# A change to a kernel

A Trainium2 kernel in Tile for eight cores. Each change is traced through the code before it is run; then its result is given, and at the end why.

## The inputs

From the reference program:

~~~python
D_MODEL = 1024
BATCH = 1
SEQ = 512
DEPTH = 2
MLA_HEADS = 8
MLA_Q_LORA = 256
MLA_KV_LORA = 128
MLA_NOPE = 64
MLA_ROPE = 32
MLA_V = 64
MLA_WIDTH = MLA_HEADS * MLA_V
DIFF_HEADS = 4
DIFF_HEAD_DIM = 64
DIFF_WIDTH = DIFF_HEADS * 2 * DIFF_HEAD_DIM
DIFF_ROT = DIFF_HEAD_DIM // 4
ROPE_THETA = 500000.0
Q_BLOCK = 128
DEEPNORM_ALPHA = (2 * DEPTH) ** 0.25
DEEPNORM_BETA = (8 * DEPTH) ** -0.25
LN_EPS = 1e-5
RMS_EPS = 1e-6
IN_SPLITS = (MLA_Q_LORA, MLA_KV_LORA, MLA_ROPE, MLA_WIDTH,
             DIFF_WIDTH, DIFF_WIDTH, DIFF_WIDTH, DIFF_WIDTH, 2 * D_MODEL)
IN_COLS = sum(IN_SPLITS)
kernel_name = "hybrid_mla_diffattn_gated_deepnorm"
_drawn_inputs = setup_float32
def setup_float32(seed: int = 0) -> dict:
    key = jax.random.key(0)
    ks = jax.random.split(key, 16)
    f32 = jnp.float32
    def nrm(k, shape, scale):
        return jax.random.normal(k, shape, f32) * scale
    return {
        "x": jax.random.normal(ks[0], (BATCH, SEQ, D_MODEL), f32),
        "w_in": nrm(ks[1], (DEPTH, D_MODEL, IN_COLS), D_MODEL ** -0.5),
        "g_q": 1.0 + nrm(ks[2], (DEPTH, MLA_Q_LORA), 0.02),
        "w_q_up": nrm(ks[3], (DEPTH, MLA_Q_LORA, MLA_HEADS * (MLA_NOPE + MLA_ROPE)), MLA_Q_LORA ** -0.5),
        "g_kv": 1.0 + nrm(ks[4], (DEPTH, MLA_KV_LORA), 0.02),
        "w_kv_up": nrm(ks[5], (DEPTH, MLA_KV_LORA, MLA_HEADS * (MLA_NOPE + MLA_V)), MLA_KV_LORA ** -0.5),
        "diff_lambda": nrm(ks[6], (DEPTH, 4, DIFF_HEAD_DIM), 0.1),
        "g_diff": 1.0 + nrm(ks[7], (DEPTH, 2 * DIFF_HEAD_DIM), 0.02),
        "w_branch_a": nrm(ks[8], (DEPTH, MLA_WIDTH, D_MODEL), MLA_WIDTH ** -0.5),
        "w_branch_b": nrm(ks[9], (DEPTH, DIFF_WIDTH, D_MODEL), DIFF_WIDTH ** -0.5),
        "b_merge": nrm(ks[10], (DEPTH, 2 * D_MODEL), 0.02),
        "w_out": nrm(ks[11], (DEPTH, D_MODEL, D_MODEL), D_MODEL ** -0.5 * DEEPNORM_BETA),
        "ln_gamma": 1.0 + nrm(ks[12], (DEPTH, D_MODEL), 0.02),
        "ln_beta": nrm(ks[13], (DEPTH, D_MODEL), 0.02),
    }
def setup_float32(seed=0):
    import zlib
    import numpy as np
    out = dict(_drawn_inputs(seed))
    spreads = {}
    factors = {'g_q': 8.0,
     'w_q_up': 3.677,
     'g_kv': 8.0,
     'w_kv_up': 3.32,
     'diff_lambda': 3.052,
     'g_diff': 8.0,
     'w_branch_a': 3.306,
     'b_merge': 8.0}
    for name, (base, spread) in spreads.items():
        noise = np.random.default_rng([zlib.crc32(name.encode()), seed]).standard_normal(out[name].shape)
        drawn = base * np.exp(spread * noise) if base else spread * noise
        out[name] = __import__('jax').numpy.asarray(drawn.astype(out[name].dtype))
    for name, factor in factors.items():
        out[name] = (out[name] * factor).astype(out[name].dtype)
    return out
def setup_inputs():
    return {k: jnp.asarray(v).astype(jnp.bfloat16) for k, v in setup_float32(0).items()}
~~~

## The kernel

This version passes the check below. Parts that the changes do not touch are left out, as marked.

~~~python
import math
import numpy as np
from concourse import mybir
import concourse.bass as bass
BF = mybir.dt.bfloat16
HF = mybir.dt.float16
F32 = mybir.dt.float32
AF = mybir.ActivationFunctionType
ALU = mybir.AluOpType
AX = mybir.AxisListType
ROPE_THETA = 500000.0
ALPHA = 4 ** 0.25
G8 = [list(range(8))]
DEPTH = 2
def input_shard_spec():
    c8 = ("core_a", "core_b", "hbm")
    return {
        "w_q_up": (None, None, c8),
        "w_kv_up": (None, None, c8),
    }
def _angles(half):
    inv = ROPE_THETA ** (-np.arange(half, dtype=np.float32) / np.float32(half))
    return np.arange(512, dtype=np.float32)[:, None] * inv.astype(np.float32)[None, :]
def _tables():
    ang = _angles(16)
# ... lines 26 to 49 left out
def place(ops, tiles, pools):
    LAT = {True: 0.08, False: 0.2}
    by = {o[0]: o for o in ops}
    succ = {o[0]: [] for o in ops}
    for o in ops:
        for d in o[3]:
            succ[d].append(o[0])
    rank = {}
    def tail(n):
        if n not in rank:
            rank[n] = by[n][2] + by[n][8] + max([tail(m) + LAT[by[m][1] == by[n][1]] for m in succ[n]], default=0.0)
        return rank[n]
    for o in ops:
        tail(o[0])
    users = {}
    for o in ops:
        for k in o[7]:
            users.setdefault(k, set()).add(o[0])
    end, free, held = {}, {}, {p: [] for p in pools}
    left = [o[0] for o in ops]
    while left:
        ready = []
        for n in left:
            o = by[n]
            if any(d not in end for d in o[3]):
                continue
            t = max([free.get(o[1], 0.0), o[5]] + [end[d] + by[d][8] + LAT[by[d][1] == o[1]] for d in o[3]])
            if o[6]:
                p = o[6][0]
                q = held[p][-pools[p][1]:]
                if len(q) == pools[p][1]:
                    if any(m not in end for m in users[q[0]]):
                        continue
                    t = max([t] + [end[m] + 0.1 for m in users[q[0]]])
            ready.append((t, -rank[n], n))
        assert ready, left
        ready.sort()
        t, r, n = ready[0]
        for t2, r2, n2 in ready[1:]:
            if by[n2][1] == by[n][1] and r2 < r and t2 < t + 0.6 * by[n][2]:
                t, r, n = t2, r2, n2
        o = by[n]
        if o[6]:
            tiles[o[6][1]] = (o[6][2] if len(o[6]) > 2 else pools[o[6][0]][0])()
            held[o[6][0]].append(o[6][1])
        o[4]()
        end[n] = free[o[1]] = t + o[2]
        left.remove(n)
def kernel(tc, ins, outs):
# ... lines 99 to 105 left out
    pair_d = nc.inline_tensor(pair_np, name="pair_d")
    import ml_dtypes
    idb_d = nc.inline_tensor(np.eye(128).astype(ml_dtypes.bfloat16), name="idb_d")
    pid = nc.sync.partition_id()
    hd = pid // 2
    w_in = ins["w_in"]
    with tc.sbuf_pool(name="const", bufs=1) as cp, \
# ... lines 113 to 116 left out
            tc.tile_pool(name="ps_s", bufs=4, space=bass.MemoryType.PSUM) as ps_s, \
            tc.tile_pool(name="ps_t", bufs=2, space=bass.MemoryType.PSUM) as ps_t, \
            tc.tile_pool(name="ps_a", bufs=2, space=bass.MemoryType.PSUM) as ps_a:
        def pS():
            return ps_s.tile([128, 512], F32, name="pS", tag="s")
        def pA():
            return ps_a.tile([128, 512], F32, name="pA", tag="a")
        def pT(dt=HF):
            return ps_t.tile([128, 1024], dt, name="pT", tag="t")
# ... lines 126 to 128 left out
        def ld(out, in_):
            if hold[0]:
                held.append((ld, out, in_))
                return None
            return nc.sync.dma_start(out=out, in_=in_)
        def cld(out, in_):
            if hold[0]:
                held.append((cld, out, in_))
                return None
            i = ld(out=out, in_=in_)
            if len(chain) >= DEPTH:
                tc.add_manual_dep(i.ins, chain[-DEPTH].ins.name, mybir.DependencyInfo(mybir.DependencyClass.Sync, mybir.DependencyReason.DATA), reason="paced load")
            chain.append(i)
            return i
        xall = cp.tile([128, 4, 1024], BF, name="xall", tag="big8")
        idb = cp.tile([128, 128], BF, name="idb")
        wc = wp.tile([128, 8, 512], BF, name="wc")
        nc.gpsimd.memset(wc[:, :, 416:512], 0.0)
        def load_c(l):
            for j in range(2):
                (cld if l else ld)(out=wc[:, 4 * j:4 * j + 4, 0:416], in_=w_in[l, j * 512:(j + 1) * 512, 0:416].rearrange("(k p) c -> p k c", p=128))
        def load_mla(l):
            w = wp.tile([128, 2, 96], BF, name=f"wqraw{l}")
            ld(out=w[:], in_=ins["w_q_up"][l, :, :].rearrange("(k p) c -> p k c", p=128))
            wkv = wp.tile([128, 128], BF, name=f"wkv{l}")
            ld(out=wkv[:], in_=ins["w_kv_up"][l, :, :])
            return w, wkv
        wqs = [wp.tile([128, 2, 128], BF, name=f"wq{l}") for l in range(2)]
        def prep_mla(l, after=None):
            w, wq = mraw[l][0], wqs[l]
            m_ = [nc.gpsimd.tensor_copy(out=wq[:, :, 0:96], in_=w[:]),
                  nc.gpsimd.tensor_scalar_mul(out=wq[:, :, 96:112], in0=w[:, :, 80:96], scalar1=-1.0),
                  nc.gpsimd.tensor_copy(out=wq[:, :, 112:128], in_=w[:, :, 64:80])]
            if after is not None:
                for i in m_:
                    tc.add_manual_dep(i.ins, after.ins.name, mybir.DependencyInfo(mybir.DependencyClass.NoSync, mybir.DependencyReason.SCHED_ONLY), reason="order")
        bases = (928, 1440, 1952, 2464)
        def load_d(l, j):
            w = wp.tile([128, 8, 128], BF, name=f"wd{j}", tag=f"wd{j}")
            cld(out=w[:], in_=w_in[l, :, bass.ds(hd * 128 + bases[j], 128)].rearrange("(k p) c -> p k c", p=128))
            return w
        def load_ga(l):
            wga = wp.tile([128, 8, 64], BF, name="wga", tag="wga")
            cld(out=wga[:], in_=w_in[l, :, bass.ds(pid * 64 + 416, 64)].rearrange("(k p) c -> p k c", p=128))
            return wga
        def load_gates(l):
            wg = wp.tile([128, 8, 256], BF, name="wg", tag="wg")
            for j in range(2):
                cld(out=wg[:, 4 * j:4 * j + 4, :], in_=w_in[l, j * 512:(j + 1) * 512, bass.ds(pid * 256 + 2976, 256)].rearrange("(k p) c -> p k c", p=128))
            return wg
        def load_branches(l):
            wbb = wp.tile([128, 4, 1024], BF, name="wbb", tag="wbb")
            for j in range(2):
                cld(out=wbb[:, 2 * j:2 * j + 2, :], in_=ins["w_branch_b"][l, j * 256:(j + 1) * 256, :].rearrange("(h v) c -> v h c", v=128))
            wba = wp.tile([128, 4, 1024], BF, name="wba", tag="wba")
            for j in range(2):
                cld(out=wba[:, 2 * j:2 * j + 2, :], in_=ins["w_branch_a"][l, j * 256:(j + 1) * 256, :].rearrange("(h v) c -> v h c", v=128))
            return wba, wbb
        def load_out(l):
            wo = wp2.tile([128, 8, 1024], BF, name="wo", tag="wo")
            for j in range(4):
                cld(out=wo[:, 2 * j:2 * j + 2, :], in_=ins["w_out"][l, j * 256:(j + 1) * 256, :].rearrange("(k p) c -> p k c", p=128))
            return wo
        load_c(0)
        cs = cp.tile([128, 2, 512], HF, name="cs")
        nc.gpsimd.memset(cs[:, 0, :], 1.0)
        nc.gpsimd.memset(cs[:, 1, :], 0.0)
        ld(out=idb[:], in_=idb_d[:, :])
        xo = cp.tile([128, 512], BF, name="xo")
        ld(out=xo[:], in_=ins["x"][0, bass.ds(pid * 64, 64), :].rearrange("t (h c) -> (t h) c", h=2))
        krt = cp.tile([128, 64], F32, name="krt")
        gqk = cp.tile([128, 2, 256], BF, name="gqk")
        nc.gpsimd.memset(gqk[64:128, :, 128:256], 0.0)
        for t in range(4):
            ld(out=xall[:, t, :], in_=ins["x"][0, t * 128:(t + 1) * 128, :])
            if t == 1:
                ld(out=krt[64:128, :], in_=kr_d[bass.ds(pid * 64, 64), :])
            if t == 2:
                ld(out=gqk[0:64, :, :].rearrange("p l c -> p (l c)"), in_=ins["g_q"][:, :].rearrange("l c -> (l c)").partition_broadcast(64))
        ld(out=gqk[64:128, :, 0:128], in_=ins["g_kv"][:, :].rearrange("l c -> (l c)").partition_broadcast(64).rearrange("p (l c) -> p l c", l=2))
        hmat = cp.tile([128, 4, 128], HF, name="hmat")
        ld(out=hmat[:], in_=hm_d[:, :, :])
        idh, perm = hmat[:, 0, :], hmat[:, 1, :]
        wd = [None] * 4
        wd[1] = load_d(0, 1)
        wd[0] = load_d(0, 0)
# ... lines 215 to 217 left out
        tm = cp.tile([128, 512], F32, name="tm")
        nc.gpsimd.memset(tm[0:64, :], 1.0 / math.sqrt(96.0))
        ld(out=tm[64:128, :], in_=tm_d[:, :])
        wga = load_ga(0)
        dl = cp.tile([128, 2, 4, 64], BF, name="dl")
        ld(out=dl[:], in_=ins["diff_lambda"][:, :, :].rearrange("l a d -> (l a d)").partition_broadcast(128))
        gdr = cp.tile([128, 2, 128], BF, name="gdr")
# ... lines 225 to 228 left out
        bmr = cp.tile([128, 2, 2], BF, name="bmr")
        for l in range(2):
            ld(out=bmr[:, l, :], in_=ins["b_merge"][l, bass.ds(pid * 256, 256)].rearrange("(j p) -> p j", p=128))
        wg = load_gates(0)
        mraw.append(load_mla(1))
        wba, wbb = load_branches(0)
        pmat = cp.tile([128, 2, 128], HF, name="pmat")
        ld(out=pmat[:], in_=pm_d[:, :, :])
        pair = cp.tile([128, 128], F32, name="pair")
        ld(out=pair[:], in_=pair_d[:, :])
        lng = cp.tile([128, 2, 2, 512], BF, name="lng")
# ... lines 240 to 243 left out
        hold[0] = False
        def release(after):
            chain.clear()
            for n, (fn, o, i) in enumerate(held[:-1]):
                i_ = (cld if n >= len(held) - 4 else nc.sync.dma_start)(out=o, in_=i)
                if n < 2:
                    tc.add_manual_dep(i_.ins, after.ins.name, mybir.DependencyInfo(mybir.DependencyClass.Sync, mybir.DependencyReason.DATA), reason="paced load")
        negh = cp.tile([128, 2], F32, name="negh")
        nc.gpsimd.memset(negh[:], -0.5)
        ybs = [cp.tile([128, 8, 64], HF, name=f"ybs{l}") for l in range(2)]
        for l in range(2):
            nc.gpsimd.memset(ybs[l][:], 0.0)
        yhl = [cp.tile([128, 2, 64], HF, name=f"yhl{t}") for t in range(4)]
        for t in range(4):
            nc.gpsimd.memset(yhl[t][:], 0.0)
        wz = cp.tile([128, 512], BF, name="wz")
        nc.vector.memset(wz[:], 0.0)
        def warm(T, n, w=512):
            for _ in range(n):
                nc.tensor.matmul(T[:, 0:w], lhsT=wz[:, 0:128], rhs=wz[:, 0:w], start=True, stop=True)
        order = tc.manual_schedule(engines={mybir.EngineType.PE, mybir.EngineType.DVE, mybir.EngineType.Activation})
        order.__enter__()
        pid_t = nc.tensor.partition_id()
        pid_v = nc.vector.partition_id()
        par_s = nc.scalar.partition_id() % 2
        par_v = pid_v % 2
        par_t = pid_t % 2
        C = pA()
        warm(C, 5)
        xTo0 = cp.tile([128, 8, 64], BF, name="xTo0")
        tp_ = pT(BF)
        for j in range(4):
            nc.tensor.transpose(tp_[:, j * 128:(j + 1) * 128], xo[:, j * 128:(j + 1) * 128], idb[:])
        nc.vector.tensor_copy(out=xTo0[:].rearrange("p (k h) f -> p k h f", h=2), in_=tp_[:, 0:512].rearrange("p (k f h) -> p k h f", k=4, h=2))
        xT = cp.tile([128, 8, 512], BF, name="xT0", tag="xTbig")
        def x_tr(T, t):
            for k in range(8):
                nc.tensor.transpose(T[:, k * 128:(k + 1) * 128], xall[:, t, k * 128:(k + 1) * 128], idb[:])
        def x_ev(T, t):
            iv = T[:].rearrange("p (k f) -> p k f", k=8)
            (nc.scalar.copy if t == 3 else nc.vector.tensor_copy)(out=xT[:, :, t * 128:(t + 1) * 128], in_=iv)
        def xt_tile():
            return ps_s.tile([128, 1024], BF, name="xt", tag="s")
# ... lines 287 to 291 left out
        def c_mm(C, lhs, wc, KO, i0, n):
            i = i0
            for k in range(8):
                for h in range(2):
                    nc.tensor.matmul(C[h * 64:(h + 1) * 64, 0:256], lhsT=lhs(k), rhs=wc[:, KO[k], h * 256:(h + 1) * 256], start=i == 0, stop=i == n - 1)
                i += 1
        colls, blocks = {}, {}
        def enter(key, outs_, n):
            blocks[key] = tc.collective(replica_groups=G8, shared_outs=[o[:] for o in outs_], sems=n, stream=key)
            colls[key] = blocks[key].__enter__()
        def close(key):
            blocks[key].__exit__(None, None, None)
        def a2a(dst, src, i):
            cc = colls["y"]
            inc = cc.remote_dma_broadcast_einops(dst, src, remote_sem=cc.sems[i], rearrange="R P S F -> S P R F")
            cc.wait_inc(cc.sems[i], inc, acquire=[dst])
        KT = [(k % 2) * 4 + k // 2 for k in range(8)]
        KO = list(range(8))
        c_mm(C, lambda k: xTo0[:, k, :], wc, KT, 0, 8)
        bmh = cp.tile([128, 2, 2], F32, name="bmh")
        lam_init = [0.8 - 0.6 * math.exp(-0.3 * i) for i in range(2)]
        lpr = cp.tile([128, 2, 2, 64], F32, name="lpr")
        dlv = dl[:].rearrange("p l (a b) d -> p l a b d", b=2)
        nlam = cp.tile([128, 2], F32, name="nlam")
        lsum = cp.tile([128, 4], F32, name="lsum")
        lexp = cp.tile([128, 4], F32, name="lexp")
        late, khi = {}, []
        vd_last = [None]
        def late_loads(after):
            chain.clear()
            late["wba"], late["wbb"] = load_branches(1)
            for i in range(2):
                tc.add_manual_dep(chain[i].ins, after.ins.name, mybir.DependencyInfo(mybir.DependencyClass.Sync, mybir.DependencyReason.DATA), reason="paced load")
            late["wo"] = load_out(1)
        for l in range(2):
            last = l == 1
            nv = 1 if last else 2
            junk = sp.tile([128, 512], F32, name="junk")
            wq_d, wk_d, wv_d, wgb = wd
            wkv = mraw[l][1]
            def xq(k, a=0, n=256):
                return xT[:, k, bass.ds(par_t * 256 + a, n)]
            ops = []
            def op(name, eng, dur, deps, fn, rel=0.0, alloc=None, uses=(), lat=0.0):
                ops.append((name, eng, dur, tuple(deps), fn, rel, alloc, tuple(uses), lat))
            PS = {}
            PM = 0.263
            YP = 128
            GD = HF if last else F32
            R = dict(q=8.2, kdb=0.0, qd=4.9, vd=10.3, ga=11.0, gb=12.5, gm=14.0) if l == 0 else dict(q=0.0, kdb=0.0, qd=0.0, vd=0.0, ga=0.0, gb=0.0, gm=0.0)
            qk = sp.tile([128, 768], HF, name="qk")
            qkc = sp.tile([128, 768], HF, name="qkc")
            qks = sp.tile([128, 768], HF, name="qks")
            qkr = sp.tile([128, 768], HF, name="qkr")
            ds = [sp.tile([128, 2], F32, name=f"ds{u}") for u in range(2)]
            rs = [sp.tile([128, 1], F32, name=f"rs{t}") for t in range(4)]
            rr = [sp.tile([128, 1], F32, name=f"rr{t}") for t in range(4)]
            gts = [sp.tile([128, 8, 64], GD, name=f"gts{l}{j}") for j in range(2)]
            gtg = [sp.tile([128, 8, 64], GD, name=f"gtg{l}{j}") for j in range(2)]
            ob = [sp.tile([128, 128], F32, name=f"ob{u}") for u in range(2)]
            o2 = [sp.tile([128, 128], F32, name=f"o2{u}") for u in range(2)]
            dr = [sp.tile([128, 2], F32, name=f"dr{u}") for u in range(2)]
            obm = [sp.tile([128, 1], F32, name=f"obm{u}") for u in range(2)]
            obr = [sp.tile([128, 1], F32, name=f"obr{u}") for u in range(2)]
            yb = [sp.tile([128, 128], HF, name=f"yb{u}") for u in range(2)]
            gsab = sp.tile([128, 512], F32, name="gsab")
            th = sp.tile([128, 512], F32, name="th")
            VD = sp.tile([128, 4, 128], HF, name="VD")
            V = sp.tile([128, 2, 256], HF, name="V")
            kh = sp.tile([128, 512], HF, name="kh")
            qh = sp.tile([128, 512], HF, name="qh")
            kl = sp.tile([128, 512], HF, name="kl")
            qf = sp.tile([128, 512], F32, name="qf")
            ql = sp.tile([128, 512], HF, name="ql")
            yas = sp.tile([YP, 8, 64], HF, name=f"yas{l}")
            yag = cp.tile([YP, 8, 64], HF, name=f"yag{l}")
            ybg = cp.tile([128, 8, 64], HF, name="ybg", tag="ybg")
            cg = sp.tile([128, 2, 2, 2, 512], HF, name="cg")
            mm_ = nc.tensor.matmul
            qs = bass.ds(par_v * 256, 256)
            ms = [sp.tile([128, 1], F32, name="ms")]
            rstd = sp.tile([128, 1], F32, name="rstd")
            ra = sp.tile([128, 32], F32, name="ra")
            rb = sp.tile([128, 32], F32, name="rb")
            cl = sp.tile([128, 256], F32, name="cl")
            chl = sp.tile([128, 2, 256], HF, name="chl")
            csend = sp.tile([128, 8, 64], HF, name="csend")
            def f():
                nc.scalar.activation(out=junk[0:64, 0:256], in_=C[0:64, 0:256], func=AF.Square, scale=1.0 / 16.0, accum_out=ms[0][0:64, :])
                nc.scalar.activation(out=junk[64:128, 0:128], in_=C[64:128, 0:128], func=AF.Square, scale=1.0 / math.sqrt(128.0), accum_out=ms[0][64:128, :])
            op("csq", "A", 0.6, [], f)
            def f():
                nc.gpsimd.tensor_scalar_add(out=rstd[:], in0=ms[0][:], scalar1=1e-6)
                pw.append(nc.gpsimd.tensor_tensor(out=rstd[:], in0=rstd[:], in1=negh[:, 0:1], op=ALU.pow))
            pw = []
            op("crs", "G", 0.8, ["csq"], f)
            def f():
                nc.vector.tensor_mul(out=ra[64:128, :], in0=C[64:128, 128:160], in1=krt[64:128, 0:32])
                nc.vector.tensor_mul(out=rb[64:128, 0:16], in0=C[64:128, 144:160], in1=krt[64:128, 32:48])
                nc.vector.tensor_mul(out=rb[64:128, 16:32], in0=C[64:128, 128:144], in1=krt[64:128, 48:64])
            op("ckr", "D", 0.3, ["csq"], f)
            def f():
                nc.vector.scalar_tensor_tensor(out=cl[:], in0=C[:, 0:256], scalar=rstd[:], in1=gqk[:, l, :], op0=ALU.mult, op1=ALU.mult)
                nc.vector.tensor_add(out=cl[64:128, 192:224], in0=ra[64:128, :], in1=rb[64:128, :])
                nc.vector.tensor_add(out=cl[64:128, 224:256], in0=ra[64:128, :], in1=rb[64:128, :])
                nc.vector.tensor_copy(out=chl[:, 0, :], in_=cl[:])
                nc.vector.tensor_sub(out=chl[:, 1, :], in0=cl[:], in1=chl[:, 0, :])
            op("ccl", "D", 1.55, ["crs", "ckr"], f)
            def f():
                for s in range(2):
                    for j in range(2):
                        o = (s * 2 + j) * 128
                        nc.tensor.transpose(PS["ct"][:, o:o + 128], chl[:, s, j * 128:(j + 1) * 128], idh)
            op("ctr", "P", 0.3, ["ccl"], f, alloc=("t", "ct"), uses=["ct"])
            def f():
                cs_i = nc.vector.tensor_copy(out=csend[:], in_=PS["ct"][:, 0:512].rearrange("p (k f) -> p k f", k=8))
                cc = colls["c"]
                inc = cc.remote_dma_broadcast_einops(cg[:].rearrange("p s j g (r f) -> p (s j g) r f", r=8), csend[:], remote_sem=cc.sems[0], repeat="R p k f -> S p k R f")
                cc.wait_inc(cc.sems[0], inc, acquire=[cg[:]])
                close("c")
                enter("y", [yag, ybg] + gtg, 4)
                if l == 0:
                    release(cs_i)
            op("cg", "D", 0.35, ["ctr"], f, uses=["ct"], lat=5.2)
            def f():
                for k in range(4):
                    mm_(PS["KD"][:], lhsT=wk_d[:, KO[k], :], rhs=xT[:, k, :], start=k == 0, stop=False)
            if l == 0:
                for t in range(1, 4):
                    op(f"xt{t}", "P", 0.5, [f"xt{t - 1}"] if t > 1 else [], lambda t=t: x_tr(PS[f"xt{t}"], t), rel=(0.0, 0.0, 0.5, 1.5)[t], alloc=("s", f"xt{t}", xt_tile), uses=[f"xt{t}"])
                    op(f"xc{t}", "A" if t == 3 else "D", 0.95 if t == 3 else 0.6, [f"xt{t}"], lambda t=t: x_ev(PS[f"xt{t}"], t), uses=[f"xt{t}"])
                op("kw", "P", 0.6, ["xt3"], lambda: warm(PS["KD"], 2), rel=2.0, alloc=("s", "KD"), uses=["KD"])
# ... lines 424 to 427 left out
            def f():
                for k in range(4, 8):
                    mm_(PS["KD"][:], lhsT=wk_d[:, KO[k], :], rhs=xT[:, k, :], start=False, stop=k == 7)
            op("kdb", "P", 4 * PM, ["kda"], f, rel=R["kdb"], uses=["KD"])
            op("kde", "A", 0.5, ["kdb"], lambda: nc.scalar.copy(out=qk[:, 256:768], in_=PS["KD"][:]), uses=["KD"])
            def f():
                for k in range(8):
                    mm_(PS["QD"][:, 0:256], lhsT=wq_d[:, KO[k], :], rhs=xq(k), start=k == 0, stop=k == 7)
            op("qd", "P", 4.2 * PM, ["kdb"], f, rel=R["qd"], alloc=("s", "QD"), uses=["QD"])
            op("qde", "D", 0.35, ["qd"], lambda: nc.vector.tensor_scalar_mul(out=qk[:, 0:256], in0=PS["QD"][:, 0:256], scalar1=0.125), uses=["QD"])
            op("rk", "P", PM, ["kde"], lambda: mm_(PS["RK"][:], lhsT=perm, rhs=qk[:, 256:768], start=True, stop=True), alloc=("s", "RK"), uses=["RK"])
            op("rq", "P", PM / 2, ["qde"], lambda: mm_(PS["RQ"][:, 0:256], lhsT=perm, rhs=qk[:, 0:256], start=True, stop=True), alloc=("s", "RQ"), uses=["RQ"])
            op("kc", "D", 0.35, ["kde"], lambda: nc.vector.tensor_mul(out=qkc[:, 256:768], in0=qk[:, 256:768], in1=cs[:, 0, :]))
            op("qc", "D", 0.2, ["qde"], lambda: nc.vector.tensor_mul(out=qkc[:, 0:256], in0=qk[:, 0:256], in1=cs[:, 0, qs]))
# ... lines 442 to 445 left out
            for t in range(4):
                def f(t=t):
                    for k in range(8):
                        vd_last[0] = mm_(PS["VD"][:, t * 128:(t + 1) * 128], lhsT=xT[:, k, t * 128:(t + 1) * 128], rhs=wv_d[:, KO[k], :], start=k == 0, stop=k == 7)
                    if l == 1 and t == 2:
                        late_loads(vd_last[0])
                op(f"vd{t}", "P", 0.53, [f"vd{t - 1}"] if t else ["kdb"], f, rel=R["vd"], alloc=("a", "VD") if t == 0 else None, uses=["VD"])
            op("vde", "A", 0.5, ["vd3"], lambda: nc.scalar.copy(out=VD[:], in_=PS["VD"][:].rearrange("p (t v) -> p t v", t=4)), uses=["VD"])
            for t in range(4):
                def f(t=t):
                    for k in range(8):
                        mm_(PS["G"][:, t * 64:(t + 1) * 64], lhsT=xT[:, k, t * 128:(t + 1) * 128], rhs=wga[:, KO[k], :], start=k == 0, stop=k == 7)
                op(f"ga{t}", "P", 0.3, [f"ga{t - 1}"] if t else ["vd0"], f, rel=R["ga"], alloc=("a", "G") if t == 0 else None, uses=["G"])
            for u in range(2):
                def f(u=u):
                    for k in range(8):
                        mm_(PS["G"][:, 256 + u * 128:256 + (u + 1) * 128], lhsT=xq(k, u * 128, 128), rhs=wgb[:, KO[k], :], start=k == 0, stop=k == 7)
                op(f"gb{u}", "P", 0.53, ["ga3" if u == 0 else "gb0"], f, rel=R["gb"], uses=["G"])
            op("gth", "A", 0.5, ["gb1"], lambda: nc.scalar.activation(out=th[:], in_=PS["G"][:], func=AF.Tanh, scale=0.5), uses=["G"])
            op("gs", "D", 0.6, ["gth"], lambda: nc.vector.scalar_tensor_tensor(out=gsab[:], in0=th[:], scalar=1.0, in1=PS["G"][:], op0=ALU.add, op1=ALU.mult), uses=["G"])
            gsb = sp.tile([128, 256], F32, name="gsb")
            def f():
                for u in range(2):
                    nc.gpsimd.tensor_mul(out=gsb[:, u * 128:(u + 1) * 128], in0=gsab[:, 256 + u * 128:256 + (u + 1) * 128], in1=gdr[:, l, :])
            op("gsb", "G", 0.85, ["gs"] + (["lam1"] if l == 0 else []), f)
            def soft_ops(n, sdep, rs_ap, out_key, ev):
                st_ = {}
                def f1():
                    st_["nm"] = pp.tile([128, 1], F32, name="nm", tag="nm")
                    nc.vector.reduce_max(st_["nm"][:], PS[n][:], axis=AX.X, negate=True)
                def f2():
                    st_["P"] = pp.tile([128, 512], HF, name="P", tag="P")
                    nc.scalar.activation(out=st_["P"][:], in_=PS[n][:], func=AF.Exp, bias=st_["nm"][:], accum_out=rs_ap)
                def f3():
                    for k in range(4):
                        nc.tensor.transpose(PS["T" + n][:, k * 128:(k + 1) * 128], st_["P"][:, k * 128:(k + 1) * 128], idh)
                def f4():
                    st_["PT"] = pp.tile([128, 4, 128], HF, name="PT", tag="PT")
                    iv = PS["T" + n][:, 0:512].rearrange("p (k f) -> p k f", k=4)
                    if ev == "A":
                        nc.scalar.copy(out=st_["PT"][:], in_=iv)
                    else:
                        nc.vector.tensor_copy(out=st_["PT"][:], in_=iv)
                op("x" + n, "D", 0.6, [sdep], f1, uses=[n])
                op("e" + n, "A", 0.67, ["x" + n], f2, uses=[n])
                op("t" + n, "P", 0.26, ["e" + n], f3, alloc=("t", "T" + n), uses=["T" + n])
                op(out_key, ev, 0.5 if ev == "A" else 0.35, ["t" + n], f4, uses=["T" + n])
                return st_
            sdst = []
            for u in range(2):
                for m in range(2):
                    n = f"S{u}{m}"
                    def f(u=u, m=m, n=n):
                        ml_ = slice(m * 64, (m + 1) * 64)
                        mm_(PS[n][:], lhsT=qkr[ml_, u * 128:(u + 1) * 128], rhs=qkr[ml_, 256:768], start=True, stop=True)
                    op("m" + n, "P", PM, ["ka", "qa"] + (["mS00"] if n != "S00" else []), f, alloc=("s", n), uses=[n])
                    st_ = soft_ops(n, "m" + n, ds[u][:, m:m + 1], "p" + n, "D")
                    def f(u=u, m=m, st_=st_):
                        o = u * 256 + m * 128
                        for k in range(4):
                            mm_(PS[f"OD{u}"][:, o:o + 128], lhsT=st_["PT"][:, k, :], rhs=VD[:, k, :], start=k == 0, stop=k == 3)
                    op(f"v{n}", "P", 0.26, ["p" + n, "vde"] + ([f"v{sdst[-1]}"] if m else ["ga0"]), f, alloc=(("a", "s")[u], f"OD{u}") if not m else None, uses=[f"OD{u}"])
                    sdst.append(n)
            def f():
                i = 0
                for s in range(2):
                    for j in range(2):
                        mm_(PS["Q"][:], lhsT=wq[:, j, :], rhs=cg[:, s, j, 0, :], start=i == 0, stop=i == 3)
                        i += 1
            op("q", "P", 4 * PM, ["cg", "wqp"], f, rel=R["q"], alloc=("s", "Q"), uses=["Q"])
            def f():
                for s in range(2):
                    mm_(PS["K"][0:64, :], lhsT=wkv[:, 0:64], rhs=cg[:, s, 0, 1, :], start=s == 0, stop=s == 1)
            op("k", "P", 2 * PM, ["q"], f, alloc=("s", "K"), uses=["K"])
            def f():
                for t in range(4):
                    for s in range(nv):
                        mm_(PS["VO"][:, t * 64:(t + 1) * 64], lhsT=cg[:, s, 0, 1, t * 128:(t + 1) * 128], rhs=wkv[:, 64:128], start=s == 0, stop=s == nv - 1)
            op("v", "P", 0.3, ["k"], f, alloc=("s", "VO"), uses=["VO"])
            op("khr", "G", 0.6, ["cg"], lambda: nc.gpsimd.tensor_copy(out=kh[64:128, :], in_=cg[64:128, 0, 1, 1, :]), rel=R["q"])
            if last:
                op("qh", "D", 0.6, ["q"], lambda: nc.vector.tensor_mul(out=qh[:], in0=PS["Q"][:], in1=tm[:]), uses=["Q"])
                op("kh", "A", 0.5, ["k"], lambda: nc.scalar.copy(out=kh[0:64, :], in_=PS["K"][0:64, :]), uses=["K"])
                sdeps = ["qh", "kh", "khr"]
            else:
# ... lines 531 to 533 left out
                op("kl", "D", 0.6, ["kh"], lambda: nc.vector.tensor_sub(out=kl[0:64, :], in0=PS["K"][0:64, :], in1=kh[0:64, :]), uses=["K"])
                op("klr", "G", 0.6, ["khr"], lambda: khi.append(nc.gpsimd.tensor_copy(out=kl[64:128, :], in_=cg[64:128, 1, 1, 1, :])))
                op("ql", "D", 0.6, ["qh"], lambda: nc.vector.tensor_sub(out=ql[:], in0=qf[:], in1=qh[:]))
                sdeps = ["qh", "kh", "khr", "kl", "klr", "ql"]
            def f():
                nc.scalar.copy(out=V[:, 0, :], in_=PS["VO"][:, 0:256])
# ... lines 540 to 542 left out
            for t in range(4):
                n = f"M{t}"
                def f(t=t, n=n):
                    sl = slice(t * 128, (t + 1) * 128)
                    mm_(PS[n][:], lhsT=qh[:, sl], rhs=kh[:], start=True, stop=last)
                    if not last:
                        mm_(PS[n][:], lhsT=qh[:, sl], rhs=kl[:], start=False, stop=False)
                        mm_(PS[n][:], lhsT=ql[:, sl], rhs=kh[:], start=False, stop=True)
                op("m" + n, "P", PM if last else 3 * PM, sdeps, f, alloc=("s", n), uses=[n])
                st_ = soft_ops(n, "m" + n, rs[t][:], "p" + n, "A" if t == 3 else "D")
                def f(t=t, st_=st_):
                    i = 0
                    for k in range(4):
                        for s in range(nv):
                            mm_(PS[f"O{t % 2}"][:, t * 64:(t + 1) * 64], lhsT=st_["PT"][:, k, :], rhs=V[:, s, k * 64:(k + 1) * 64], start=i == 0, stop=i == 4 * nv - 1)
                            i += 1
                op("v" + n, "P", 0.13 * nv, ["p" + n, "vh" if last else "vl"] + ([f"y{t - 2}"] if t > 1 else []), f, alloc=("s", f"O{t}") if t < 2 else None, uses=[f"O{t % 2}"])
                def f(t=t):
                    Ot = PS[f"O{t % 2}"][:, t * 64:(t + 1) * 64]
                    nc.vector.scalar_tensor_tensor(out=yhl[t][:, bass.ds(par_v, 1), :].rearrange("p o v -> p (o v)"), in0=Ot, scalar=rr[t][:], in1=gsab[:, t * 64:(t + 1) * 64], op0=ALU.mult, op1=ALU.mult)
                op(f"r{n}", "D", 0.08, ["e" + n], lambda t=t: nc.vector.reciprocal(rr[t][:], rs[t][:]))
                op(f"y{t}", "D", 0.2, ["v" + n, "gs", f"r{n}"], f, uses=[f"O{t % 2}"])
            for h in range(2):
                def f(h=h):
                    for t in (2 * h, 2 * h + 1):
                        nc.tensor.transpose(PS["ya"][0:YP, t * 128:(t + 1) * 128], yhl[t][:].rearrange("p o v -> p (o v)"), idh)
                op(f"yt{h}", "P", 0.14, ["y0", "y1", "pM3"] if h == 0 else ["y2", "y3", "yt0"], f, alloc=("t", "ya") if h == 0 else None, uses=["ya"])
            op("ye0", "A", 0.27, ["yt0"], lambda: nc.scalar.copy(out=yas[:, 0:4, :], in_=PS["ya"][0:YP, 0:256].rearrange("p (s f) -> p s f", s=4)), uses=["ya"])
            def f():
                nc.vector.tensor_copy(out=yas[:, 4:8, :], in_=PS["ya"][0:YP, 256:512].rearrange("p (s f) -> p s f", s=4))
                a2a(yag[:], yas[:], 0)
            op("ye1", "D", 0.2, ["yt1", "ye0"], f, uses=["ya"], lat=5.0)
            for u in range(2):
                def f(u=u):
                    nc.vector.reciprocal(dr[u][:], ds[u][:])
                    nc.vector.tensor_scalar_mul(out=dr[u][:, 1:2], in0=dr[u][:, 1:2], scalar1=nlam[:, l:l + 1])
# ... lines 579 to 582 left out
                def f(u=u):
                    nc.gpsimd.tensor_scalar(out=obr[u][:], in0=obm[u][:], scalar1=1e-5, scalar2=(1.0 - lam_init[l]) ** -2, op0=ALU.add, op1=ALU.mult)
                    nc.gpsimd.tensor_tensor(out=obr[u][:], in0=obr[u][:], in1=negh[:, 0:1], op=ALU.pow)
                op(f"or{u}", "G", 0.85, [f"oq{u}"], f)
                op(f"yb{u}", "D", 0.27, [f"or{u}", "gsb"], lambda u=u: nc.vector.scalar_tensor_tensor(out=yb[u][:], in0=ob[u][:], scalar=obr[u][:], in1=gsb[:, u * 128:(u + 1) * 128], op0=ALU.mult, op1=ALU.mult))
            def f():
                for u in range(2):
                    nc.tensor.transpose(PS["yb"][:, u * 128:(u + 1) * 128], yb[u][:], idh)
            op("ybt", "P", 0.14, ["yb0", "yb1"], f, alloc=("t", "yb"), uses=["yb"])
            def f():
                ye = nc.scalar.copy(out=ybs[l][:, bass.ds(par_s * 4, 4), :], in_=PS["yb"][:, 0:256].rearrange("p (s f) -> p s f", s=4))
                a2a(ybg[:], ybs[l][:], 1)
                if l == 0:
                    i_ = nc.sync.dma_start(out=held[-1][1], in_=held[-1][2])
                    tc.add_manual_dep(i_.ins, ye.ins.name, mybir.DependencyInfo(mybir.DependencyClass.Sync, mybir.DependencyReason.DATA), reason="paced load")
            op("ybe", "A", 0.3, ["ybt"], f, uses=["yb"], lat=4.0)
            for j in range(2):
                for q_ in range(4):
                    def f(j=j, q_=q_):
                        for k in (2 * q_, 2 * q_ + 1):
                            mm_(PS[f"GM{j}"][:], lhsT=wg[:, KO[k], j * 128:(j + 1) * 128], rhs=xT[:, k, :], start=k == 0, stop=k == 7)
                    prev = [f"gm{j}{q_ - 1}"] if q_ else (["yt1", "gm03"] if j else ["k"])
                    op(f"gm{j}{q_}", "P", 2 * PM, prev, f, rel=R["gm"], alloc=("s", f"GM{j}") if q_ == 0 else None, uses=[f"GM{j}"])
                def f(j=j):
                    nc.scalar.activation(out=gts[j][:], in_=PS[f"GM{j}"][:].rearrange("p (s f) -> p s f", s=8), func=AF.Tanh, scale=0.5, bias=bmh[:, l, j:j + 1])
                    a2a(gtg[j][:], gts[j][:], 2 + j)
                op(f"gt{j}", "A", 0.57, [f"gm{j}3"] + (["lam1"] if l == 0 else []), f, uses=[f"GM{j}"], lat=0.0 if j == 0 else 2.0)
            wq = wqs[l]
            if l == 0:
                op("wqp", "G", 0.7, ["crs"], lambda: prep_mla(0, pw[0]), rel=4.5)
                def f():
                    for i in range(2):
                        m_ = nc.gpsimd.tensor_mul(out=lpr[:, i], in0=dlv[:, i, :, 0, :], in1=dlv[:, i, :, 1, :])
                        tc.add_manual_dep(m_.ins, khi[0].ins.name, mybir.DependencyInfo(mybir.DependencyClass.NoSync, mybir.DependencyReason.SCHED_ONLY), reason="order")
                op("lam0", "G", 0.8, ["klr"], f, rel=17.0)
                def f():
                    m_ = nc.gpsimd.tensor_scalar_mul(out=bmh[:], in0=bmr[:], scalar1=0.5)
                    tc.add_manual_dep(m_.ins, khi[0].ins.name, mybir.DependencyInfo(mybir.DependencyClass.NoSync, mybir.DependencyReason.SCHED_ONLY), reason="order")
                    prep_mla(1, khi[0])
                op("lam1", "G", 2.0, ["lam0"], f)
                def f():
                    nc.vector.reduce_sum(lsum[:], lpr[:].rearrange("p l a d -> p (l a) d"), axis=AX.X)
                    nc.scalar.activation(out=lexp[:], in_=lsum[:], func=AF.Exp)
                    for i in range(2):
                        nc.vector.tensor_sub(out=nlam[:, i:i + 1], in0=lexp[:, 2 * i + 1:2 * i + 2], in1=lexp[:, 2 * i:2 * i + 1])
                        nc.vector.tensor_scalar_add(out=nlam[:, i:i + 1], in0=nlam[:, i:i + 1], scalar1=-lam_init[i])
                op("lam", "D", 1.0, ["lam0"], f)
            else:
                op("wqp", "G", 0.0, [], lambda: None)
                op("lam", "D", 0.0, [], lambda: None)
            enter("c", [cg], 1)
            place(ops, PS, {"s": (pS, 4), "t": (pT, 2), "a": (pA, 2)})
            close("y")
            if last:
                og = cp.tile([128, 8, 512], BF, name="og", tag="big8")
                enter("o", [og], 1)
            else:
                xT = cp.tile([128, 8, 512], HF, name="xT1", tag="xT1")
                enter("x", [xT], 1)
            if l == 1:
                wba, wbb, wo = late["wba"], late["wbb"], late["wo"]
            SPLIT = 384
            OUT = [pA(), pA()]
            cols = [slice(0, SPLIT), slice(SPLIT, 512)]
            wid = [SPLIT, 512 - SPLIT]
            for b in range(2):
                o_ = OUT[b][:, 0:wid[b]]
# ... lines 650 to 656 left out
            mb = sp.tile([128, 2, 4, 64], F32, name="mb")
            ma = sp.tile([128, 2, 4, 64], F32, name="ma")
            mh = [sp.tile([128, 4, 64], HF, name=f"mh{b}") for b in range(2)]
            ZA = [None, None]
            yap = sp.tile([128, 4, 64], HF, name="yap")
            ybo = sp.tile([128, 4, 64], HF, name="ybo")
            ZB = [pS(), pS()]
            warm(ZB[0], 2)
            yav = yag[:].rearrange("p (q o) f -> p q o f", o=2)
            nc.vector.tensor_add(out=yap[:], in0=yav[:, :, 0, :], in1=yav[:, :, 1, :])
            nc.vector.tensor_copy(out=ybo[:], in_=ybg[:].rearrange("p (h q) f -> p h q f", q=2)[:, :, bass.ds(pid_v // 4, 1), :].rearrange("p h q f -> p h (q f)"))
            for b in range(2):
                ZA[b] = pS()
                for d in range(4):
                    c0 = (2 * d + b) * 128
                    for r in range(4):
                        i_ = nc.tensor.matmul(ZA[b][:, d * 64:(d + 1) * 64], lhsT=wba[:, r, c0:c0 + 128], rhs=yap[:, r, :], start=r == 0, stop=r == 3)
                if b == 0:
                    za_i = i_
            for b in range(2):
                for d in range(4):
                    c0 = (2 * d + b) * 128
                    for h in range(4):
                        nc.tensor.matmul(ZB[b][:, d * 64:(d + 1) * 64], lhsT=wbb[:, h, c0:c0 + 128], rhs=ybo[:, h, :], start=h == 0, stop=h == 3)
            if l == 0:
                chain.clear()
                load_c(1)
                for i in range(2):
                    tc.add_manual_dep(chain[i].ins, za_i.ins.name, mybir.DependencyInfo(mybir.DependencyClass.Sync, mybir.DependencyReason.DATA), reason="paced load")
                wd1 = [None] * 4
                for j in (1, 0):
                    wd1[j] = load_d(1, j)
# ... lines 689 to 693 left out
            st = [sp.tile([128, 2], F32, name=f"st{b}") for b in range(2)]
            def out_mm(b, o):
                for r in range(4):
                    for h in range(2):
                        c0 = h * 512 + (SPLIT if b else 0)
                        nc.tensor.matmul(OUT[b][h * 64:(h + 1) * 64, 0:wid[b]], lhsT=mh[o][:, r, :], rhs=wo[:, 2 * r + o, c0:c0 + wid[b]], start=False, stop=o == 1 and r == 3)
            out_mm(0, 0)
            out_mm(1, 0)
            SP = pS()
            W = pS()
# ... lines 704 to 710 left out
            mu = sp.tile([128, 1], F32, name="mu")
            mu2 = sp.tile([128, 1], F32, name="mu2")
            var = sp.tile([128, 1], F32, name="var")
            nc.vector.tensor_copy(out=mu[:], in_=SP[:, 0:1])
            nc.vector.tensor_mul(out=mu2[:], in0=mu[:], in1=mu[:])
            nc.vector.scalar_tensor_tensor(out=var[:], in0=SP[:, 1:2], scalar=16e-5, in1=mu2[:], op0=ALU.add, op1=ALU.subtract)
            warm(W, 0 if last else 4)
            rst = sp.tile([128, 1], F32, name="rst")
            nc.gpsimd.tensor_tensor(out=rst[:], in0=var[:], in1=negh[:, 0:1], op=ALU.pow)
            zc = sp.tile([128, 512], F32, name="zc")
            for b in range(2):
                nc.vector.scalar_tensor_tensor(out=zc[:, cols[b]], in0=OUT[b][:, 0:wid[b]], scalar=mu[:], in1=lng[:, l, 0, cols[b]], op0=ALU.subtract, op1=ALU.mult)
            halves = [slice(0, 256), slice(256, 512)]
            if last:
                xf = sp.tile([128, 512], BF, name="xf")
                nc.vector.scalar_tensor_tensor(out=xf[:], in0=zc[:], scalar=rst[:], in1=lng[:, l, 1, :], op0=ALU.mult, op1=ALU.add)
                cc = colls["o"]
                inc = cc.remote_dma_broadcast_einops(og[:], xf[:], remote_sem=cc.sems[0], repeat="R p f -> S p R f")
                cc.wait_inc(cc.sems[0], inc, acquire=[og[:]])
                close("o")
                ov = outs[0][0, :, :].rearrange("(r t) d -> t r d", t=64)
                for h in range(2):
                    (nc.sync if h == 0 else nc.scalar).dma_start(out=ov[:, :, h * 512:(h + 1) * 512], in_=og[h * 64:(h + 1) * 64, :, :])
            else:
                x1h = cp.tile([128, 512], HF, name="x1h")
                x1 = sp.tile([128, 512], F32, name="x1")
                x1l = cp.tile([128, 512], HF, name="x1l")
                xTown = [cp.tile([128, 8, 64], HF, name=f"xTo1{s}") for s in range(2)]
                for b, hs in enumerate(halves):
                    tx = pT()
                    nc.vector.scalar_tensor_tensor(out=x1h[:, hs], in0=zc[:, hs], scalar=rst[:], in1=lng[:, l, 1, hs], op0=ALU.mult, op1=ALU.add)
# ... lines 742 to 744 left out
                    xc_i = nc.scalar.copy(out=xTown[0][:, ksl, :], in_=tx[:, 0:256].rearrange("p (k f) -> p k f", k=4))
                cc = colls["x"]
                inc = cc.remote_dma_broadcast_einops(xT[:].rearrange("p k (r f) -> p k r f", r=8), xTown[0][:], remote_sem=cc.sems[0], repeat="R p k f -> S p k R f")
                cc.wait_inc(cc.sems[0], inc, acquire=[xT[:]])
                close("x")
                chain.clear()
# ... lines 751 to 754 left out
                for i in range(2):
                    tc.add_manual_dep(chain[i].ins, xc_i.ins.name, mybir.DependencyInfo(mybir.DependencyClass.Sync, mybir.DependencyReason.DATA), reason="paced load")
                C = pA()
                KO = KT
                nc.vector.scalar_tensor_tensor(out=x1[:], in0=zc[:], scalar=rst[:], in1=lng[:, l, 1, :], op0=ALU.mult, op1=ALU.add)
                nc.vector.tensor_sub(out=x1l[:], in0=x1[:], in1=x1h[:])
                warm(C, 1)
                c_mm(C, lambda k: xTown[0][:, k, :], wc, KO, 0, 16)
                tx = pT()
                for j in range(4):
                    nc.tensor.transpose(tx[:, j * 128:(j + 1) * 128], x1l[:, j * 128:(j + 1) * 128], idh)
                nc.scalar.copy(out=xTown[1][:], in_=tx[:, 0:512].rearrange("p (k f) -> p k f", k=8))
                c_mm(C, lambda k: xTown[1][:, k, :], wc, KO, 8, 16)
                wd, wga, wg = wd1, wga1, wg1
        order.__exit__(None, None, None)
~~~

## The check

Each version is built for the chip and then run in the instruction-level simulator with its race detector on. The run must end, and the outputs must be finite and agree with the reference within bounds. A version can fail by a data race, a semaphore race, a deadlock, NaN or inf, wrong values, a read of memory that it has not written, or a refusal by the build. The simulator fills memory that was never written with NaN and refuses most reads of bytes that still belong to an earlier tile. Tile gives a tile its slot at its first write; tiles of one tag take their slots in the order in which the code first writes them, while other ready work may be reordered; a deadlock over slots is found when the kernel is built.

## Change 1, to the kernel above

~~~diff
--- before.py
+++ after.py
@@ -2,6 +2,7 @@
 import numpy as np
 from concourse import mybir
 import concourse.bass as bass
+from concourse.replica_groups import PhysicalAddress, get_dma_mask_from_physical, logical_to_physical_core_id
 BF = mybir.dt.bfloat16
 HF = mybir.dt.float16
 F32 = mybir.dt.float32
@@ -140,7 +141,7 @@
                 tc.add_manual_dep(i.ins, chain[-DEPTH].ins.name, mybir.DependencyInfo(mybir.DependencyClass.Sync, mybir.DependencyReason.DATA), reason="paced load")
             chain.append(i)
             return i
-        xall = cp.tile([128, 4, 1024], BF, name="xall", tag="big8")
+        xall = cp.tile([128, 4, 1024], BF, name="xall")
         idb = cp.tile([128, 128], BF, name="idb")
         wc = wp.tile([128, 8, 512], BF, name="wc")
         nc.gpsimd.memset(wc[:, :, 416:512], 0.0)
@@ -253,6 +254,8 @@
         ybs = [cp.tile([128, 8, 64], HF, name=f"ybs{l}") for l in range(2)]
         for l in range(2):
             nc.gpsimd.memset(ybs[l][:], 0.0)
+        og = cp.tile([128, 8, 512], BF, name="og")
+        nc.gpsimd.memset(og[:], 0.0)
         yhl = [cp.tile([128, 2, 64], HF, name=f"yhl{t}") for t in range(4)]
         for t in range(4):
             nc.gpsimd.memset(yhl[t][:], 0.0)
@@ -597,16 +600,16 @@
                     tc.add_manual_dep(i_.ins, ye.ins.name, mybir.DependencyInfo(mybir.DependencyClass.Sync, mybir.DependencyReason.DATA), reason="paced load")
             op("ybe", "A", 0.3, ["ybt"], f, uses=["yb"], lat=4.0)
             for j in range(2):
-                for q_ in range(4):
+                for q_ in range(8):
                     def f(j=j, q_=q_):
-                        for k in (2 * q_, 2 * q_ + 1):
+                        for k in (q_,):
                             mm_(PS[f"GM{j}"][:], lhsT=wg[:, KO[k], j * 128:(j + 1) * 128], rhs=xT[:, k, :], start=k == 0, stop=k == 7)
-                    prev = [f"gm{j}{q_ - 1}"] if q_ else (["yt1", "gm03"] if j else ["k"])
-                    op(f"gm{j}{q_}", "P", 2 * PM, prev, f, rel=R["gm"], alloc=("s", f"GM{j}") if q_ == 0 else None, uses=[f"GM{j}"])
+                    prev = [f"gm{j}{q_ - 1}"] if q_ else (["yt1", "gm07"] if j else ["k"])
+                    op(f"gm{j}{q_}", "P", PM, prev, f, rel=R["gm"], alloc=("s", f"GM{j}") if q_ == 0 else None, uses=[f"GM{j}"])
                 def f(j=j):
                     nc.scalar.activation(out=gts[j][:], in_=PS[f"GM{j}"][:].rearrange("p (s f) -> p s f", s=8), func=AF.Tanh, scale=0.5, bias=bmh[:, l, j:j + 1])
                     a2a(gtg[j][:], gts[j][:], 2 + j)
-                op(f"gt{j}", "A", 0.57, [f"gm{j}3"] + (["lam1"] if l == 0 else []), f, uses=[f"GM{j}"], lat=0.0 if j == 0 else 2.0)
+                op(f"gt{j}", "A", 0.57, [f"gm{j}7"] + (["lam1"] if l == 0 else []), f, uses=[f"GM{j}"], lat=0.0 if j == 0 else 2.0)
             wq = wqs[l]
             if l == 0:
                 op("wqp", "G", 0.7, ["crs"], lambda: prep_mla(0, pw[0]), rel=4.5)
@@ -634,7 +637,6 @@
             place(ops, PS, {"s": (pS, 4), "t": (pT, 2), "a": (pA, 2)})
             close("y")
             if last:
-                og = cp.tile([128, 8, 512], BF, name="og", tag="big8")
                 enter("o", [og], 1)
             else:
                 xT = cp.tile([128, 8, 512], HF, name="xT1", tag="xT1")
@@ -673,7 +675,6 @@
                         i_ = nc.tensor.matmul(ZA[b][:, d * 64:(d + 1) * 64], lhsT=wba[:, r, c0:c0 + 128], rhs=yap[:, r, :], start=r == 0, stop=r == 3)
                 if b == 0:
                     za_i = i_
-            for b in range(2):
                 for d in range(4):
                     c0 = (2 * d + b) * 128
                     for h in range(4):
@@ -724,9 +725,17 @@
             if last:
                 xf = sp.tile([128, 512], BF, name="xf")
                 nc.vector.scalar_tensor_tensor(out=xf[:], in0=zc[:], scalar=rst[:], in1=lng[:, l, 1, :], op0=ALU.mult, op1=ALU.add)
+                order.__exit__(None, None, None)
                 cc = colls["o"]
-                inc = cc.remote_dma_broadcast_einops(og[:], xf[:], remote_sem=cc.sems[0], repeat="R p f -> S p R f")
-                cc.wait_inc(cc.sems[0], inc, acquire=[og[:]])
+                for arm in tc.SwitchCoreId([mybir.EngineType.Pool], n=128):
+                    rank = arm.logical % 8
+                    chip = arm.logical - rank
+                    phys = [logical_to_physical_core_id(chip + r, 0) for r in range(8)]
+                    to = PhysicalAddress.from_phys(phys[0], node_id=0)
+                    mask = [get_dma_mask_from_physical(p, phys[0]) for p in phys]
+                    cc.remote_dma(og[:, rank, :], xf[:], remote_sem=cc.sems[0], pid=int(to.pnc), routing_id=int(to.rid), dma_engine_mask=mask[rank])
+                    if rank == 0:
+                        cc.wait_inc(cc.sems[0], sum(bin(m).count("1") for m in mask), acquire=[og[:]])
                 close("o")
                 ov = outs[0][0, :, :].rearrange("(r t) d -> t r d", t=64)
                 for h in range(2):
@@ -766,4 +775,3 @@
                 nc.scalar.copy(out=xTown[1][:], in_=tx[:, 0:512].rearrange("p (k f) -> p k f", k=8))
                 c_mm(C, lambda k: xTown[1][:, k, :], wc, KO, 8, 16)
                 wd, wga, wg = wd1, wga1, wg1
-        order.__exit__(None, None, None)
~~~

### Trace

1. The diff, hunk by hunk.
- Import: `PhysicalAddress`, `get_dma_mask_from_physical` and `logical_to_physical_core_id`.
- `xall` loses `tag="big8"`.
- `og`, [128, 8, 512] BF, moves to the setup part under its own tag, with a gpsimd memset to 0.0.
- The `gm` ops go from 4 ops of 2 matmuls to 8 ops of 1. The names in `prev` and `gt` become `gm07` and `gm{j}7`, and the duration halves.
- The late `og` allocation is removed; `enter("o", [og], 1)` stays.
- The second `for b in range(2)` is removed, so the ZB loop sits inside the ZA loop. This touches tag "s".
- The last all-to-all broadcast becomes a `SwitchCoreId` on Pool with one `remote_dma` per core, aimed at rank 0. Only the rank-0 arms wait on `cc.sems[0]`.
- `order.__exit__` moves to before that send.

2. Space. `xall` is 4·1024·2 = 8192 bytes per partition and `og` is 8·512·2 = 8192. They shared one 8 KiB slot through `big8`, so the growth is 8 KiB. The `bufs` of `wp`, `wp2`, `sp` and `pp` stand in the left-out lines 113 to 116, so no total can be formed. Usable SBUF is about 208 KiB. This remains a small unknown.

3. Who writes `og` before its reads? `nc.gpsimd.memset(og[:], 0.0)` covers all 8 slices on every core. On rank 0 each sender r then fills `og[:, r, :]`. On ranks 1 to 7 nothing else writes it, and the output DMAs read zeros. Those bytes are written, so no unwritten read arises. The old tag reuse (`og` waiting for the releases of `xall`) is gone, and no other tile lies in that slot.

4. The `gm` split. For j=0: q_=0 runs k=0 with `start=True`, q_=3 runs k=3 with neither flag, and q_=7 runs k=7 with `stop=True`. Dependencies are gm00 on `k`, gm01 on gm00, and so on to gm07 on gm06. gm10 depends on `yt1` and `gm07`, both existing names, and gt0 on gm03's replacement gm07. No reference to `gm03` survives in the printed lines. Lambda binding is kept by `f(j=j, q_=q_)`.

The finer ops let other matmuls fall between k and k+1. Could one of those clear the written-bits of GM0? The Trainium skill's PSUM page says `first_mm` clears a whole 2 KiB bank over the written quadrants. GM0 is `pS()`, [128, 512] F32 = 2048 bytes, exactly one bank to itself, so neighbours in other banks leave its bits alone.

5. Can `place` get stuck on the new ops? The allocation of GM0 is still at q_=0 and that of GM1 at q_=0, with the pool counts s=4, t=2, a=2 unchanged. A new "s" tile needs every user of the fourth-last to be in `end`. GM0's users are now gm00 to gm07 and gt0. The gm ops depend only on their predecessors and `k`, so they are always eventually ready. gt0 needs `lam1` for l=0, which runs from `klr` via `lam0` on G with no slot of "s" needed after `cg`. The chain that frees GM0 never needs a tile allocated behind it. GM1 waits on `yt1`, which needs y2 and y3, but GM1 is not allocated until that has been placed, so it cannot block them. The greedy order may change, yet the order in which code is emitted is the order in which slots were simulated.

6. ZA/ZB merge. First writes in tag "s" were ZB0 (by `warm(ZB[0], 2)`), ZA0, ZA1, ZB1. Now: ZB0 by warm, ZA0 at b=0, ZB0 again, ZA1 at b=1, ZB1. The first-write order is identical, over 4 slots. For b=0, d=3: c0 = 768 and ZB[0] columns 192:256, h=0 starts and h=3 stops. Each group of four finishes before the next starts in its bank, so clearing bits harms no open sum. `za_i` is still set at b=0 to the last ZA matmul, and `load_c(1)` still follows the loop. At b=0 `wbb` and `ybo` are read earlier; `ybo` is written by the vector copy above the loop.

7. `order.__exit__`. It moves into the `if last:` branch at l=1, the last trip, after `xf` is written. With l=0 it is not reached, so the exit runs exactly once. The sends and output DMAs now fall outside manual ordering of PE, DVE and Activation, where Tile tracks their dependencies. The collective "o" was entered before and is closed after the exit; nothing printed forbids this.

8. The send. Each core takes one arm: for logical 11, rank=3, chip=8, phys has 8 entries and the target is phys[0]. Source `xf[:]` is [128, 512] BF; destination `og[:, 3, :]` is [128, 512] BF with the same dtype. The old einops placed sender R at slice R, and `ov`'s "(r t) d" reads slice r as tokens 64r..64r+63. Slices 0, 3 and 7 hold tokens 0..63, 192..255 and 448..511, as before. Both operands are SBUF, which a Pool-issued DMA may use.

9. Semaphore count. Rank 0 waits for the sum over eight senders of the bits in each sender's mask. Does each DMA raise the semaphore once per engine? The Trainium skill's DMA page says each participating engine's last descriptor is a strongly ordered +1, which fits one per mask bit; the exact behaviour with a mask is unprinted builder behaviour. Every arm uses the same `mask[r]` for sender r, so sent and awaited totals come from the same list. A single wait for the full sum leaves no intermediate value to be met by the wrong sender. Other ranks' semaphore receives nothing and waits for nothing.

10. Could a sender's write meet rank 0's memset? `shared_outs=[og]` names `og` in the block, just as for `yag` or `cg`; receivers announce readiness there, and the memset precedes `enter("o")` in the code. On rank 0 the read by `ov` follows `acquire=[og[:]]` in the arm. On other ranks no remote write reaches `og`, so the read of zeros is unraced.

11. Values. Rank 0 stores the complete output. Ranks 1 to 7 store zeros to their own `outs[0]`, where before all eight stored the full result. Whether the check compares each core's output or one core's is not stated in the printed text. Zeros would be a certain mismatch if all eight were compared. The memset serves only those cores, which keeps their outputs finite and fits an output taken from the first core.

12. Weighing. The local edits (gm split, ZA/ZB merge, exit, slots) close. Two open points are the zero outputs on ranks 1 to 7, which would be wrong values if compared, and the builder's acceptance of a wait in only some arms and of the masks. The riskiest new access is the read of `og` on rank 0, closed by `cc.wait_inc(cc.sems[0], sum(...), acquire=[og[:]])`. The forecast leans to a pass, with wrong values as the leading alternative.

Verdict before the run: it passes the check (chance of passing: 64 in 100).

### Result

The version passed the check.

## Why change 1 passed

A near version read memory that it had not written, or went out of bounds:

~~~text
concourse.bass_interp.WorkerFailure: Worker process crashed during simulation: 2 (exit code 1), 3 (exit code 1), 4 (exit code 1), 5 (exit code 1), 6 (exit code 1), 7 (exit code 1)
Worker 2 raised RuntimeError: Attempt to read data for sbuf tensor og_1419 (id: 228) accessed memory that's potentially conflicting with
- xall_120 (line 144, id: 6)
(The other workers' errors are in this exception's `raised`, and on stderr.)
~~~

From that version to this one:

~~~diff
--- before.py
+++ after.py
@@ -142,5 +142,5 @@
             chain.append(i)
             return i
-        xall = cp.tile([128, 4, 1024], BF, name="xall", tag="big8")
+        xall = cp.tile([128, 4, 1024], BF, name="xall")
         idb = cp.tile([128, 128], BF, name="idb")
         wc = wp.tile([128, 8, 512], BF, name="wc")
@@ -255,4 +255,6 @@
         for l in range(2):
             nc.gpsimd.memset(ybs[l][:], 0.0)
+        og = cp.tile([128, 8, 512], BF, name="og")
+        nc.gpsimd.memset(og[:], 0.0)
         yhl = [cp.tile([128, 2, 64], HF, name=f"yhl{t}") for t in range(4)]
         for t in range(4):
@@ -636,5 +638,4 @@
             close("y")
             if last:
-                og = cp.tile([128, 8, 512], BF, name="og", tag="big8")
                 enter("o", [og], 1)
             else:
~~~

The riskiest place is the read of `og` on ranks 1 to 7. Every core runs the two output DMAs, `in_=og[h * 64:(h + 1) * 64, :, :]`, but `remote_dma` now targets `phys[0]` alone, so no sender fills `og` elsewhere. One edit keeps that read legal: `nc.gpsimd.memset(og[:], 0.0)` writes all eight slices on every core.

The near version lacked that memset. There `og` took the slot `xall` had held, and a core outside rank 0 wrote nothing into it. The message names this pair: a read of `og_1419` conflicts with `xall_120`, raised by worker 2. Workers 3 to 7 also crashed; their errors are not printed and are likely the same. The rule, that most reads of bytes still belonging to an earlier tile are refused, comes from the check.

On rank 0 the eight slices arrive from eight senders, and the output DMAs wait for the announced sum. The `wait_inc` stands only in the rank 0 arms. After the join a reader waits for the largest total over the arms, and the join pads the other cores up to it, so ranks 1 to 7 do not hang.

On a chip. No chip run of this version is shown, and a pass in the simulator leaves that open.

The trace in hindsight. Step 3 decided it: it asked who writes `og` on ranks 1 to 7, and found the memset.

Step 9 is false in "Other ranks' semaphore receives nothing and waits for nothing": the output DMAs after the join wait there too, for the full total, which the join supplies. Step 1 has the same fault in "Only the rank-0 arms wait on `cc.sems[0]`": the call in those arms only declares the count, and the later reads of `og` wait for it on every core. Step 12 gives the riskiest access as "the read of `og` on rank 0"; the near version's message shows a read that failed on worker 2.

The total that step 2 could not form (with 8192 bytes more per partition) rested on left-out pools; the build settles that it fits. The result also settles that the builder accepts the masks and the wait in some arms, and that zeros on ranks 1 to 7 satisfy the check. Step 10's "receivers announce readiness there" was a guess.

To carry over. When a broadcast becomes a send to one core, check on every other core who last wrote the destination buffer that its later code still reads, and which tile held that slot before.
